# Two-layer hybrid transformer: pooling and attention mixers, dense and expert feed-forward

A Trainium2 kernel in Tile, and a series of changes to it. Each change is traced through the code, then its result is given.

The kernel keeps 256 tokens in `xs` and runs a mixer per layer, then a dense feed-forward block and a mixture of eight experts with two per token. TensorE multiplies F32R high and low halves that `split_evac` makes with a ScalarE copy and a VectorE subtraction. In `moe`, `route` ranks the logits, `Group` gathers tokens into slots by 0/1 masks `pm`, and `run` lays the work of wide (128-slot) and narrow (64-slot) jobs on numbered steps through `at` (before a step) and `then` (after it). PSUM banks come from three tags, `A` with 4 slots, `S` with 2 and `T` with 2, and SBUF tiles rotate by tag in the same way. Data dependences and the release of slots order the engines.

## The inputs

The reference program's inputs, by name, type and shape:

~~~text
x: float32 [1, 256, 1024]
norm_mix: float32 [2, 1024]
w_in: float32 [2, 1024, 2048]
w_pool: float32 [2, 4, 128, 128]
pool_scale: float32 [2, 512]
attn_gain: float32 [2, 512]
w_out: float32 [2, 1024, 1024]
norm_ffn: float32 [2, 1024]
ffn_wg: float32 [1, 1024, 2816]
ffn_wu: float32 [1, 1024, 2816]
ffn_wd: float32 [1, 2816, 1024]
w_router: float32 [1, 1024, 8]
moe_wg: float32 [1, 8, 1024, 3584]
moe_wu: float32 [1, 8, 1024, 3584]
moe_wd: float32 [1, 8, 3584, 1024]
final_norm: float32 [1024]
~~~

## The kernel

This version passes the check below. Parts that the changes do not touch are left out, as marked.

~~~python
from contextlib import ExitStack
import numpy as np
import concourse.bass as bass
import concourse.tile as tile
from concourse import mybir
from concourse.bass import ds
from concourse._compat import with_exitstack
F32 = mybir.dt.float32
F32R = mybir.dt.float32r
BF16 = mybir.dt.bfloat16
I32 = mybir.dt.int32
AF = mybir.ActivationFunctionType
ALU = mybir.AluOpType
EngineType = mybir.EngineType
AX = mybir.AxisListType
P = 128
SEQ = 256
NT = 2
D = 1024
NK = 8
DEPTH = 2
NH = 8
HD = 64
NG = 4
D_FF = 2816
NFU = D_FF // 256
NE = 8
D_FFE = 3584
NC_E = D_FFE // 512
EPS = 1e-6
NEG = -1e30
PIECE = 2048
VROW = NH * 65 + 64
PAD = 16
HALF = PIECE // 2
RAW_BUFS = 9
MORE_BUFS = 3
SPLIT_BUFS = 4
LOOKAHEAD = 2
WARM = 4, 5, 5
NO = NE - 1
NN = 3
HP = P // 2
WIDE_AHEAD = 3
G_MIX = 0
G_FFN = 16
G_POOL = 32
G_ATTN = 40
G_END = 48
C_ID = 0
C_GAIN = 128
C_CT = C_GAIN + G_END
C_BIAS = C_CT + 384
C_INV = C_BIAS + 384
C_TRI = C_INV + 64
C_TIE = C_TRI + 128
C_FIN = C_CT
C_IOTA = C_FIN + D
C_END = C_IOTA + 128
@with_exitstack
def hybrid_kernel(ctx: ExitStack, tc: tile.TileContext, x_d, cst_d, fin_d, router_d,
                  wpool_d, win_d, wout_d, ffn_d, moe_d, out_d):
    nc = tc.nc
    const = ctx.enter_context(tc.tile_pool(name="const", bufs=1))
    ring = ctx.enter_context(tc.tile_pool(name="ring", bufs=RAW_BUFS))
    small = ctx.enter_context(tc.tile_pool(name="small", bufs=2))
    work = ctx.enter_context(tc.tile_pool(name="work", bufs=2))
    ps = ctx.enter_context(tc.tile_pool(name="ps", bufs=2, space=bass.MemoryType.PSUM))
    xs = const.tile([P, NT, D], F32, name="xs")
    cst = const.tile([P, C_END], F32, name="cst")
    router = const.tile([P, NK, NE], F32, name="router")
# ... lines 72 to 75 left out
    junk = const.tile([P, 512], BF16, name="junk")
    half = const.tile([P, 1], F32, name="half")
# ... lines 78 to 81 left out
    def nm(s):
        uid[0] += 1
        return f"{s}_{uid[0]}"
    def bank(tag, bufs):
        return ps.tile([P, 512], F32, tag=tag, name=nm("ps" + tag), bufs=bufs)
    def bank_a():
        return bank("A", 4)
    def bank_s():
        return bank("S", 2)
    def bank_t():
        return bank("T", 2)
    more = []
    oneb = None
    turn = [0]
    def raw_tile():
        i = turn[0]
        turn[0] += 1
        if more and i % (RAW_BUFS + MORE_BUFS) >= RAW_BUFS:
            return more[0].tile([P, PIECE], F32, tag="more", name=nm("raw"), bufs=MORE_BUFS)
        return ring.tile([P, PIECE], F32, tag="raw", name=nm("raw"), bufs=RAW_BUFS)
    class Split:
        def __init__(self, src, whole=True, dmas=1):
            self.raw = raw_tile()
            n = PIECE // dmas
            for i in range(dmas):
                nc.sync.dma_start(self.raw[:, i * n:(i + 1) * n], src[..., i * n:(i + 1) * n])
            self.parts = [None, None]
            if whole:
                for i in range(2):
                    self.part(i)
        def part(self, i):
            hi = ring.tile([P, HALF], F32R, tag="hi", name=nm("hi"), bufs=SPLIT_BUFS)
            lo = ring.tile([P, HALF], F32R, tag="lo", name=nm("lo"), bufs=SPLIT_BUFS)
            v = self.raw[:, i * HALF:(i + 1) * HALF]
            nc.scalar.activation(hi, v, AF.Copy)
            nc.vector.tensor_tensor(lo, v, hi.bitcast(F32), op=ALU.subtract)
            self.parts[i] = (hi, lo)
        def at(self, c0, n):
            i, c = divmod(c0, HALF)
            return tuple(v[:, c:c + n] for v in self.parts[i])
    stage = Split
    def mm3(out, x, w, first, last, x_moves=False):
        for i, (a, b) in enumerate(((x[0], w[0]), (x[1], w[0]), (x[0], w[1]))):
            lhs, rhs = (b, a) if x_moves else (a, b)
            nc.tensor.matmul(out, lhs, rhs, start=first and i == 0, stop=last and i == 2)
    def sumsq(ss, i, src, n):
        nc.scalar.activation(junk, src, AF.Square, scale=n ** -0.5, accum_out=ss[:, i:i + 1])
    def rstd_to(out, ss, parts):
        mean = small.tile([P, 1], F32, tag="mean", name=nm("mean"), bufs=4)
        if parts == 2:
            nc.vector.tensor_scalar(mean, ss[:, 0:1], ss[:, 1:2], EPS, op0=ALU.add, op1=ALU.add)
        else:
            nc.vector.tensor_scalar(mean, ss[:, 0:1], EPS, None, op0=ALU.add)
        nc.gpsimd.tensor_tensor(out, mean, half, op=ALU.pow)
    def new_ss():
        return small.tile([P, 2], F32, tag="ss", name=nm("ss"), bufs=4)
    def split_evac(*parts):
        for hi, lo, src, g in parts:
            if g is None:
                nc.scalar.activation(hi, src, AF.Copy)
            else:
                nc.scalar.activation(hi, src, AF.Copy, scale=g)
        for hi, lo, src, g in parts:
            if g is None:
                nc.vector.tensor_tensor(lo, src, hi.bitcast(F32), op=ALU.subtract)
            else:
                nc.vector.scalar_tensor_tensor(lo, src, g, hi.bitcast(F32), op0=ALU.mult, op1=ALU.subtract)
    def gain(base, k):
        return gains[:, base + k:base + k + 1]
    def turned(src, nk, hi, lo, k0, t, gbase):
        for kb in range(0, nk, 4):
            pt = bank_t()
            for k in range(4):
                nc.tensor.transpose(pt[:, k * P:(k + 1) * P], src[:, (kb + k) * P:(kb + k + 1) * P], ident)
            for k in range(4):
                split_evac((hi[:, k0 + kb + k, t * P:(t + 1) * P], lo[:, k0 + kb + k, t * P:(t + 1) * P],
                            pt[:, k * P:(k + 1) * P], gain(gbase, kb + k)))
    def idle(bank, n):
        for _ in range(n):
            nc.tensor.matmul(bank[:, P:512], oneb, oneb.unsqueeze(1).to_broadcast([P, 3, P]), start=True, stop=True)
    class Norm:
        def __init__(self):
            self.r = small.tile([P, NT], F32, tag="r", name=nm("r"), bufs=2)
        def of(self, t):
            return self.r[:, t:t + 1]
        def add(self, t, acc, prev):
            for nb in range(2):
                v = xs[:, t, nb * 512:(nb + 1) * 512]
                if prev is None:
                    nc.vector.tensor_tensor(v, v, acc[nb, t], op=ALU.add)
                else:
                    nc.vector.scalar_tensor_tensor(v, acc[nb, t], prev.of(t), v, op0=ALU.mult, op1=ALU.add)
        def stats(self, t):
            ss = new_ss()
            for nb in range(2):
                sumsq(ss, nb, xs[:, t, nb * 512:(nb + 1) * 512], D)
            rstd_to(self.of(t), ss, 2)
        def spread(self, pool):
            bank = bank_t()
            one = pool.tile([P, P], F32, tag="one", name=nm("one"), bufs=1)
            nc.gpsimd.memset(one, 1.0)
            for t in range(NT):
                diag = pool.tile([P, P], F32, tag="diag", name=nm("diag"), bufs=2)
                nc.vector.tensor_scalar(diag, ident, self.of(t), None, op0=ALU.mult)
                nc.tensor.matmul(bank[:, t * P:(t + 1) * P], one, diag, start=True, stop=True)
            bc = pool.tile([P, SEQ], F32, tag="rbc", name=nm("rbc"), bufs=1)
            nc.vector.tensor_copy(bc, bank[:, 0:SEQ])
            return bc.unsqueeze(1).to_broadcast([P, 2, SEQ])
    def tok(hi, lo, k, t):
        return hi[:, k, t * P:(t + 1) * P], lo[:, k, t * P:(t + 1) * P]
    def hpair(pool):
        return (pool.tile([P, NK, SEQ], F32R, tag="hh", name=nm("hh"), bufs=2),
                pool.tile([P, NK, SEQ], F32R, tag="hl", name=nm("hl"), bufs=2))
    def mixer(l, pool, norm, hh, hl, early=None):
        wpool = pool.tile([P, NG, P], F32, tag="wpool", name=nm("wpool"), bufs=1)
        va = pool.tile([P, NT, VROW], F32, tag="va", name=nm("va"), bufs=1)
        nc.gpsimd.memset(va, 1.0)
        up = pool.tile([P, NG, PAD + SEQ], F32, tag="up", name=nm("up"), bufs=1)
        nc.gpsimd.memset(up[:, :, 0:PAD], 0.0)
        qT = pool.tile([P, 4, SEQ], F32, tag="qT", name=nm("qT"), bufs=1)
        kT = pool.tile([P, 4, SEQ], F32, tag="kT", name=nm("kT"), bufs=1)
        def proj_t(piece, evac):
            w = stage(win_d[l, piece])
            pb = bank_a()
            for cb in range(2):
                for k in range(NK):
                    mm3(pb[:, cb * 256:(cb + 1) * 256], (hh[:, k, :], hl[:, k, :]), w.at(k * 256 + cb * P, P),
                        k == 0, k == NK - 1, x_moves=True)
            evac(pb.rearrange("p (c t) -> p c t", c=2))
        def scores(h):
            r0 = (h % 2) * HD
            q = qT[r0:r0 + HD, h // 2, :]
            k = kT[r0:r0 + HD, h // 2, :]
            sb = bank_s()
            nc.tensor.matmul(sb[:, 0:384], identb, biasb, start=True, stop=False)
            nc.tensor.matmul(sb[:, 128:384], q[:, P:SEQ], k, start=False, stop=False)
            nc.tensor.matmul(sb[:, 0:128], q[:, 0:P], k[:, 0:P], start=False, stop=True)
            m = small.tile([P, 2], F32, tag="m", name=nm("m"), bufs=4)
            nc.vector.tensor_reduce(m[:, 0:1], sb[:, 0:128], axis=AX.X, op=ALU.max)
            nc.vector.tensor_reduce(m[:, 1:2], sb[:, 128:384], axis=AX.X, op=ALU.max)
            nm_ = small.tile([P, 2], F32, tag="nm", name=nm("nm"), bufs=4)
            nc.vector.tensor_tensor(nm_, m, negr, op=ALU.mult)
            p = pool.tile([P, 512], F32, tag="p", name=nm("p"), bufs=4)
            nc.scalar.activation(p[:, 0:128], sb[:, 0:128], AF.Exp, bias=nm_[:, 0:1], scale=norm.of(0))
            nc.scalar.activation(p[:, 128:384], sb[:, 128:384], AF.Exp, bias=nm_[:, 1:2], scale=norm.of(1))
            return p
        wv = early or [stage(win_d[l, i]) for i in range(2)]
        if l == 0:
            nc.sync.dma_start(cst[:, C_CT:C_END], cst_d[:, C_CT:C_END])
            nc.sync.dma_start(router, router_d)
        nc.sync.dma_start(wpool, wpool_d[l])
        for t in range(NT):
            vb = bank_a()
            for i in range(2):
                for k in range(4):
                    kk = 4 * i + k
                    mm3(vb, tok(hh, hl, kk, t), wv[i].at(k * 512, 512), kk == 0, kk == NK - 1)
            nc.scalar.activation(va[:, t, 0:NH * 65].rearrange("p (h c) -> p h c", c=65)[:, :, 0:HD],
                                 vb.rearrange("p (h c) -> p h c", c=HD), AF.Copy, scale=norm.of(t))
        identb = pool.tile([P, P], BF16, tag="identb", name=nm("identb"), bufs=1)
        nc.vector.tensor_copy(identb, ident)
        biasb = pool.tile([P, 384], BF16, tag="biasb", name=nm("biasb"), bufs=1)
        nc.vector.tensor_copy(biasb, cst[:, C_BIAS:C_BIAS + 384])
        negr = small.tile([P, NT], F32, tag="negr", name=nm("negr"), bufs=2)
        nc.vector.tensor_scalar(negr, norm.r, -1.0, None, op0=ALU.mult)
        rbc = norm.spread(pool)
        probs = []
        for hb in range(2):
            proj_t(2 + 2 * hb, lambda v: nc.scalar.activation(qT[:, 2 * hb:2 * hb + 2, :], v, AF.Copy, scale=HD ** -0.5))
            proj_t(3 + 2 * hb, lambda v: nc.vector.tensor_tensor(kT[:, 2 * hb:2 * hb + 2, :], v, rbc, op=ALU.mult))
            for h in range(4 * hb, 4 * hb + 4):
                probs.append(scores(h))
        y = [pool.tile([P, D], F32, tag="xn", name=nm("y"), bufs=2) for t in range(NT)]
        for h in range(NH):
            pt = bank_t()
            for j in range(3):
                src = probs[h][:, (0, 128, 256)[j]:(0, 128, 256)[j] + P]
                nc.tensor.transpose(pt[:, j * P:(j + 1) * P], src, ident)
            pm = pool.tile([P, 384], F32, tag="pm", name=nm("pm"), bufs=2)
            nc.vector.tensor_tensor(pm, pt[:, 0:384], cst[:, C_CT:C_CT + 384], op=ALU.mult)
            pv = bank_s()
            nc.tensor.matmul(pv[:, 0:P], pm[:, 0:P], va[:, 0, h * 65:h * 65 + P], start=True, stop=True)
            nc.tensor.matmul(pv[:, P:2 * P], pm[:, P:2 * P], va[:, 0, h * 65:h * 65 + P], start=True, stop=False)
            nc.tensor.matmul(pv[:, P:2 * P], pm[:, 2 * P:3 * P], va[:, 1, h * 65:h * 65 + P], start=False, stop=True)
            rd = small.tile([P, 2], F32, tag="rd", name=nm("rd"), bufs=4)
            pvt = pv[:, 0:2 * P].rearrange("p (t c) -> p t c", t=NT)
# ... lines 268 to 273 left out
        def y_part(k0, t, src, gbase):
            part = y[t][:, k0 * P:k0 * P + 512]
            ss = new_ss()
            sumsq(ss, 0, src, 512)
            r = small.tile([P, 1], F32, tag="ry", name=nm("ry"), bufs=4)
            rstd_to(r, ss, 1)
            nc.vector.tensor_scalar(part, src, r, None, op0=ALU.mult)
            turned(part, 4, yh, yl, k0, t, gbase)
        for g2 in range(2):
# ... lines 283 to 285 left out
            for step in range(2 * g2 + 2):
# ... lines 287 to 289 left out
                nxt = pool.tile([P, 2, PAD + SEQ], F32, tag=f"win{step % 2}", name=nm("win"), bufs=1)
# ... lines 291 to 297 left out
                head = pool.tile([P, PAD], F32, tag="head", name=nm("head"), bufs=2)
# ... lines 299 to 306 left out
        def out_proj(kh, nb, t, w):
            for k in range(4):
                kk = 4 * kh + k
                mm3(acc[nb, t], tok(yh, yl, kk, t), w.at(k * 512, 512), kk == 4, kk == 3)
# ... lines 311 to 322 left out
    def dense_ffn(l, i, pool, norm, hh, hl):
        acc = {(nb, t): bank_a() for t in range(NT) for nb in range(2)}
        def gated(a, ub):
            nc.vector.tensor_tensor(a, a, ub, op=ALU.mult)
            return a
        def a_tile(n):
            return work.tile([P, 512], F32, tag="a", name=nm("a"), bufs=2)[:, 0:n]
        def parted(a):
            ah = pool.tile([P, 512], F32R, tag="p", name=nm("ah"), bufs=4)
            al = pool.tile([P, 512], F32R, tag="p", name=nm("al"), bufs=4)
            split_evac((ah, al, a, None))
            return ah, al
# ... lines 335 to 365 left out
        def down_part(j, parts, w, t):
            for kk in range(2):
                c = kk * 256 + t * P
                for nb in range(2):
                    mm3(acc[nb, t], (parts[0][:, c:c + P], parts[1][:, c:c + P]), w.at(kk * D + nb * 512, 512),
                        j == 0 and kk == 0, j == NFU - 1 and kk == 1)
# ... lines 372 to 383 left out
    def handover(pool, gbase, acc=None, close=None, prev=None):
        norm = Norm()
        hh, hl = hpair(pool)
        for t in range(NT):
            if close is not None:
                close(t)
                norm.add(t, acc, prev)
            turned(xs[:, t, :], NK, hh, hl, 0, t, gbase)
            norm.stats(t)
        return norm, hh, hl
    def moe(l, pool, acc, close):
        hnh = pool.tile([P, NT, D], F32R, tag="hnh", name="hnh", bufs=1)
        hnl = pool.tile([P, NT, D], F32R, tag="hnl", name="hnl", bufs=1)
        logits = pool.tile([P, NT, NE], F32, tag="logits", name="logits", bufs=1)
        sel = pool.tile([P, NT, NE], BF16, tag="sel", name="sel", bufs=1)
        tie = cst[:, C_TIE:C_TIE + 64].rearrange("p (e j) -> p e j", j=NE)
        norm = Norm()
        grouter = pool.tile([P, NK, NE], F32, tag="grouter", name="grouter", bufs=1)
        nc.vector.tensor_tensor(grouter, router, gains[:, G_FFN + l * NK:G_FFN + (l + 1) * NK].unsqueeze(2)
                                .to_broadcast([P, NK, NE]), op=ALU.mult)
        nonlocal oneb
        trib = pool.tile([P, P], BF16, tag="trib", name="trib", bufs=1)
        nc.gpsimd.tensor_copy(trib, cst[:, C_TRI:C_TRI + P])
        oneb = pool.tile([P, P], BF16, tag="oneb", name="oneb", bufs=1)
        nc.gpsimd.memset(oneb, 1.0)
        def route(t):
            xn = xs[:, t, :]
            lb = bank_s()
            for kb in range(0, NK, 4):
                pt = bank_t()
                for k in range(4):
                    nc.tensor.transpose(pt[:, k * P:(k + 1) * P], xn[:, (kb + k) * P:(kb + k + 1) * P], ident)
                hk = work.tile([P, 512], F32, tag="a", name=nm("hk"), bufs=2)
                if kb:
                    nc.vector.tensor_copy(hk, pt)
                else:
                    nc.scalar.activation(hk, pt, AF.Copy)
                for k in range(4):
                    nc.tensor.matmul(lb[:, 0:NE], hk[:, k * P:(k + 1) * P], grouter[:, kb + k, :],
                                     start=kb + k == 0, stop=kb + k == NK - 1)
            norm.stats(t)
            nc.vector.tensor_scalar(logits[:, t, :], lb[:, 0:NE], norm.of(t), None, op0=ALU.mult)
            if t:
                idle(lb, WARM[0])
            shape = [P, NE, NE]
            l_e = logits[:, t, :].unsqueeze(2).to_broadcast(shape)
            l_j = logits[:, t, :].unsqueeze(1).to_broadcast(shape)
            gt = pool.tile(shape, F32, tag="gt", name=nm("gt"), bufs=2)
            eq = pool.tile(shape, F32, tag="eq", name=nm("eq"), bufs=2)
            nc.vector.tensor_tensor(eq, l_j, l_e, op=ALU.is_equal)
            nc.vector.tensor_tensor(gt, l_j, l_e, op=ALU.is_gt)
            nc.vector.tensor_tensor(eq, eq, tie, op=ALU.mult)
            nc.vector.tensor_tensor(gt, gt, eq, op=ALU.add)
            rank = pool.tile([P, NE], F32, tag="rank", name=nm("rank"), bufs=2)
            nc.vector.tensor_reduce(rank, gt, axis=AX.X, op=ALU.add)
            nc.vector.tensor_scalar(sel[:, t, :], rank, 1.5, None, op0=ALU.is_lt)
            split_evac((hnh[:, t, :], hnl[:, t, :], xn, norm.of(t)))
        for t in range(NT):
            close(t)
            norm.add(t, acc, None)
            route(t)
        cb = bank_s()
        nc.tensor.matmul(cb[:, 0:8], trib, sel[:, 0, :], start=True, stop=True)
        idle(cb, WARM[1])
        nc.tensor.matmul(cb[:, 8:16], oneb, sel[:, 0, :], start=True, stop=False)
        nc.tensor.matmul(cb[:, 8:16], trib, sel[:, 1, :], start=False, stop=True)
        idle(cb, WARM[2])
        slot = pool.tile([P, NT, NE], F32, tag="slot", name="slot", bufs=1)
        nc.vector.tensor_tensor(slot, sel, cb[:, 0:16].rearrange("p (t e) -> p t e", e=NE), op=ALU.mult)
        class Group:
            def __init__(self, wide, narrow=None):
                self.wide, self.narrow = wide, narrow
                self.n = P if narrow is None else P + HP
                self.pm = pool.tile([P, NT, 2 * P], F32R, tag="pm", name=nm("pm"), bufs=2)
                self.banks = {}
                wide.group, wide.col = self, 0
                wide.xg = [pool.tile([P, NK, P], F32R, tag=tag, name=nm(tag), bufs=2) for tag in ("xh", "xl")]
                if narrow is not None:
                    narrow.group, narrow.col = self, 1
                    narrow.xg = pool.tile([P, NK, HP], F32, tag="xs", name=nm("xn"), bufs=2)
            def mask(self, i):
                t, col = i % NT, i // NT
                if col == 0:
                    nc.vector.tensor_scalar(self.pm[:, t, 0:P], cst[:, C_IOTA:C_IOTA + P], self.wide.slot_col(t),
                                            None, op0=ALU.is_equal)
                elif self.narrow is not None:
                    nc.vector.tensor_scalar(self.pm[:, t, P:2 * P].rearrange("p (b s) -> p b s", b=2),
                                            cst[:, C_IOTA:C_IOTA + HP].unsqueeze(1).to_broadcast([P, 2, HP]),
                                            self.narrow.slot_col(t), None, op0=ALU.is_equal)
            def gather(self, j):
                bank = self.banks[j] = bank_t()
                for i in range(2):
                    k = 2 * j + i
                    n = 0
                    for part in (hnh, hnl):
                        for t in range(NT):
                            nc.tensor.matmul(bank[:, i * 256:i * 256 + self.n], part[:, t, k * P:(k + 1) * P],
                                             self.pm[:, t, 0:self.n], start=n == 0, stop=n == 3)
                            n += 1
            def evac(self, j):
                bank = self.banks.pop(j)
                parts = []
                for i in range(2):
                    k = 2 * j + i
                    g = gain(G_FFN + l * NK, k)
                    parts.append((self.wide.xg[0][:, k, :], self.wide.xg[1][:, k, :], bank[:, i * 256:i * 256 + P], g))
                    if self.narrow is not None:
                        nc.scalar.activation(self.narrow.xg[:, k, :], bank[:, i * 256 + P:i * 256 + P + HP], AF.Copy,
                                             scale=g)
                split_evac(*parts)
        class Job:
            def __init__(self, src, slot_col, gate_col):
                self.src, self.slot_col, self.gate_col = src, slot_col, gate_col
                self.y = None
                self.banks = {}
            def turn_mask(self):
                self.tb = bank_t()
                for t in range(NT):
                    nc.tensor.transpose(self.tb[:, t * P:(t + 1) * P],
                                        self.group.pm[:, t, self.col * P:(self.col + 1) * P].bitcast(F32), ident)
            def evac_mask(self):
                self.pT = pool.tile([P, NT * P], F32R, tag=self.kind + "pT", name=nm("pT"), bufs=1)
                nc.scalar.activation(self.pT, self.tb[:, 0:NT * P], AF.Copy)
            def evac_y(self, nb):
                yh = pool.tile([P, 512], F32R, tag="ah", name=nm("yh"), bufs=2)
                yl = pool.tile([P, 512], F32R, tag="al", name=nm("yl"), bufs=2)
                split_evac((yh, yl, self.y[nb], None))
                self.yp[nb] = yh, yl
            def add(self, nb, t):
                xv = xs[:, t, nb * 512:(nb + 1) * 512]
                nc.vector.scalar_tensor_tensor(xv, self.banks.pop((nb, t)), self.gate_col(t), xv, op0=ALU.mult, op1=ALU.add)
        class Wide(Job):
            kind = "w"
            splits = True
            def start(self):
                self.y = [bank_s() for nb in range(2)]
                self.yp = {}
            def evac(self, nb):
                self.evac_y(nb)
            def scatter(self, nb, t):
                b = self.banks[nb, t] = bank_s()
                for i in range(2):
                    nc.tensor.matmul(b, self.pT[:, t * P:(t + 1) * P], self.yp[nb][i], start=i == 0, stop=i == 1)
        class Narrow(Job):
            kind = "n"
            splits = False
            def start(self):
                self.y = [bank_a()]
                self.yp = {}
            def evac(self, nb):
                if nb == 0:
                    self.evac_y(0)
            def scatter(self, nb, t):
                b = self.banks[nb, t] = bank_a()
                rows = slice(nb * HP, (nb + 1) * HP)
                for i in range(2):
                    nc.tensor.matmul(b, self.pT[rows, t * P:(t + 1) * P], self.yp[0][i][rows, :], start=i == 0, stop=i == 1)
        class Chunk:
            def __init__(self, job, c):
                self.job, self.c = job, c
                self.n = 512 if job.splits else 256
            def silu(self):
                self.a = work.tile([P, 512], F32, tag="a", name=nm("a"), bufs=2)[:, 0:self.n]
                nc.scalar.activation(self.a, self.g[:, 0:self.n], AF.Silu)
            def gate_up(self):
                nc.vector.tensor_tensor(self.a, self.a, self.u[:, 0:self.n], op=ALU.mult)
            def turn(self):
                self.tb = bank_t()
                for j in range(self.n // P):
                    nc.tensor.transpose(self.tb[:, j * P:(j + 1) * P], self.a[:, j * P:(j + 1) * P], ident)
            def evac(self):
                if self.job.splits:
                    self.ah = pool.tile([P, 512], F32R, tag="ah", name=nm("ah"), bufs=2)
                    self.al = pool.tile([P, 512], F32R, tag="al", name=nm("al"), bufs=2)
                    split_evac((self.ah, self.al, self.tb, None))
                else:
                    self.aT = pool.tile([P, 256], F32, tag="aT", name=nm("aT"), bufs=1)
                    nc.vector.tensor_copy(self.aT, self.tb[:, 0:256])
# ... lines 562 to 590 left out
        def run(items, gathers):
# ... lines 592 to 600 left out
            before, after = {}, {}
            def at(s, f, *a):
                before.setdefault(s, []).append((f, a))
            def then(s, f, *a):
                after.setdefault(s, []).append((f, a))
            for n, ch in enumerate(chunks):
                b, nx, job = base[n], base[n + 1], ch.job
                final = n == len(chunks) - 1
                if ch.c == 3:
                    then(b + 1, job.turn_mask)
                    at(b + 2, job.evac_mask)
                at(b + 4, ch.silu)
                at(b + 8, ch.gate_up)
                if final:
                    then(b + 9, ch.turn)
                    at(b + 10, ch.evac)
                else:
                    then(nx - 1 if n else nx + 3, ch.turn)
                    at(nx + 5, ch.evac)
                if ch.c == NC_E - 1 and not final:
                    e0 = base[n + 2]
                    for i in range(4):
                        if job.splits:
                            nb, t = divmod(i, 2)
                            s = e0 + 1 + i
                        else:
                            t, nb = divmod(i, 2)
                            s = e0 + 2 + t
                        if i % 2 == 0:
                            at(e0 + i, job.evac, i // 2)
                        then(s, job.scatter, nb, t)
                        at(e0 + 3 + i, job.add, nb, t)
                if (job, ch.c) in gathers:
                    make = gathers[job, ch.c]
                    made = []
                    for i in range(4):
                        at(b + i, lambda i=i, made=made, make=make: (made or made.append(make()), made[0].mask(i)))
                    for j in range(4):
                        then(b + 7 + j, lambda j=j, made=made: made[0].gather(j))
                        at(b + 8 + j, lambda j=j, made=made: made[0].evac(j))
            pieces = {}
            def fetch(s):
                kind, n, h = steps[s]
                if h % 2 == 0:
                    i = {"g": 0, "u": 2, "d": 4}[kind] + h // 2
                    pieces[s] = pieces[s + 1] = Split(chunks[n].job.src(chunks[n].c, i), whole=False)
                if chunks[n].job.splits:
                    pieces[s].part(h % 2)
            for s in range(LOOKAHEAD):
# ... lines 650 to 671 left out
            for t in range(NT):
                for nb in range(2):
                    job.scatter(nb, t)
                    job.add(nb, t)
                final_stats(t)
        first = Wide(lambda c, i: moe_d[0, c, i], lambda t: slot[:, t, 0:1], lambda t: gate[:, t, 0:1])
        g0 = Group(first)
        for i in range(NT):
            g0.mask(i)
        for j in range(NK // 2):
            g0.gather(j)
            g0.evac(j)
        nb_ = bank_t()
        for t in range(NT):
            nc.tensor.matmul(nb_[:, 0:NE], oneb, sel[:, t, :], start=t == 0, stop=t == NT - 1)
        counts = pool.tile([P, NE], F32, tag="counts", name="counts", bufs=1)
        nc.vector.tensor_copy(counts, nb_[:, 0:NE])
        shape7 = [P, NO, NO]
        c_e = counts[:, 1:NE].unsqueeze(2).to_broadcast(shape7)
        c_j = counts[:, 1:NE].unsqueeze(1).to_broadcast(shape7)
        less = pool.tile(shape7, F32, tag="less", name="less", bufs=1)
        same = pool.tile(shape7, F32, tag="same", name="same", bufs=1)
# ... lines 694 to 697 left out
        order = pool.tile([P, NO], F32, tag="order", name="order", bufs=1)
        nc.vector.tensor_reduce(order, less, axis=AX.X, op=ALU.add)
        iota0 = pool.tile([P, NO], F32, tag="iota0", name="iota0", bufs=1)
        nc.vector.tensor_scalar(iota0, cst[:, C_IOTA:C_IOTA + NO], -1.0, None, op0=ALU.add)
        place = pool.tile(shape7, F32, tag="place", name="place", bufs=1)
        nc.vector.tensor_tensor(place, order.unsqueeze(1).to_broadcast(shape7), iota0.unsqueeze(2).to_broadcast(shape7),
                                op=ALU.is_equal)
        def placed(out, v):
            tmp = pool.tile(shape7, F32, tag="placed", name=nm("placed"), bufs=2)
            nc.vector.tensor_tensor(tmp, place, v.unsqueeze(1).to_broadcast(shape7), op=ALU.mult)
            nc.vector.tensor_reduce(out, tmp, axis=AX.X, op=ALU.add)
        which = pool.tile([P, NO], F32, tag="which", name="which", bufs=1)
        placed(which, cst[:, C_IOTA:C_IOTA + NO])
        which_i = pool.tile([P, NO], I32, tag="which_i", name="which_i", bufs=1)
        nc.vector.tensor_copy(which_i, which)
        slot_o = pool.tile([P, NT, NO], F32, tag="slot_o", name="slot_o", bufs=1)
        for t in range(NT):
            placed(slot_o[:, t, :], slot[:, t, 1:NE])
        gate = pool.tile([P, NT, NE], F32, tag="gate", name="gate", bufs=1)
        mx = pool.tile([P, NT], F32, tag="mx", name="mx", bufs=1)
        nc.vector.tensor_reduce(mx, logits, axis=AX.X, op=ALU.max)
        dif = pool.tile([P, NT, NE], F32, tag="dif", name="dif", bufs=1)
        nc.vector.tensor_tensor(dif, logits, mx.unsqueeze(2).to_broadcast([P, NT, NE]), op=ALU.subtract)
        nc.scalar.activation(dif, dif, AF.Exp)
        nc.vector.tensor_tensor(dif, dif, sel, op=ALU.mult)
        den = pool.tile([P, NT], F32, tag="den", name="den", bufs=1)
        nc.vector.tensor_reduce(den, dif, axis=AX.X, op=ALU.add)
        rden = pool.tile([P, NT], F32, tag="rden", name="rden", bufs=1)
        nc.vector.reciprocal(rden, den)
        nc.vector.tensor_tensor(gate, dif, rden.unsqueeze(2).to_broadcast([P, NT, NE]), op=ALU.mult)
        gate_o = pool.tile([P, NT, NO], F32, tag="gate_o", name="gate_o", bufs=1)
        for t in range(NT):
            placed(gate_o[:, t, :], gate[:, t, 1:NE])
        room = pool.tile([P, NE], F32, tag="room", name="room", bufs=1)
        nc.vector.memset(room[:, 0:1], float(P))
        nc.vector.tensor_scalar(room[:, 1:NE], order, NN - 0.5, float(HP - P), op0=ALU.is_lt, op1=ALU.mult)
        nc.vector.tensor_scalar(room[:, 1:NE], room[:, 1:NE], float(P), None, op0=ALU.add)
        for t in range(NT):
            nc.vector.tensor_tensor(slot[:, t, 1:NE], slot[:, t, 1:NE], room[:, 1:NE], op=ALU.subtract)
        nc.vector.tensor_tensor(counts, counts, room, op=ALU.subtract)
        nc.vector.tensor_scalar(counts, counts, 0.0, None, op0=ALU.max)
        most = pool.tile([P, 1], F32, tag="most", name="most", bufs=1)
        nc.vector.tensor_reduce(most, counts, axis=AX.X, op=ALU.max)
        most_i = pool.tile([P, 1], I32, tag="most_i", name="most_i", bufs=1)
        nc.vector.tensor_copy(most_i, most)
        nc.gpsimd.dma_start(fin, fin_d.partition_broadcast(P))
        def ordered(kind, r):
            held = []
            def src(c, i):
                if not held:
                    held.append(nc.values_load(which_i[0:1, r:r + 1], engines=[EngineType.SP], min_val=1, max_val=NE - 1,
                                               skip_runtime_bounds_check_because="the place of one of seven experts"))
                return moe_d[ds(held[0], 1), c, i].rearrange("a p d -> p (a d)")
            return kind(src, lambda t: slot_o[:, t, r:r + 1], lambda t: gate_o[:, t, r:r + 1])
# ... lines 752 to 768 left out
        with tc.If(n_most > 0):
            nc.vector.tensor_scalar(slot[:, :, 0], slot[:, :, 0], float(P), None, op0=ALU.subtract)
            with tc.For_i(0, NE) as e:
                cnt = small.tile([P, 1], I32, tag="cnt", name="cnt")
# ... lines 773 to 775 left out
                with tc.If(n_e > 0):
                    sg_ = small.tile([P, 2, NT], F32, tag="slot_gate", name="slot_gate")
                    for t in range(NT):
                        nc.vector.tensor_copy(sg_[:, 0, t:t + 1], slot[:, t, ds(e, 1)])
                        nc.vector.tensor_copy(sg_[:, 1, t:t + 1], gate[:, t, ds(e, 1)])
                    job = Wide(lambda c, i: moe_d[ds(e, 1), c, i].rearrange("a p d -> p (a d)"),
                               lambda t: sg_[:, 0, t:t + 1], lambda t: sg_[:, 1, t:t + 1])
                    over = Group(job)
                    for i in range(NT):
                        over.mask(i)
                    for j in range(NK // 2):
                        over.gather(j)
                        over.evac(j)
                    run([(job, c) for c in range(NC_E)], {})
            for t in range(NT):
                final_stats(t)
    fin = cst[:, C_FIN:C_FIN + D]
    rfin = const.tile([P, NT], F32, name="rfin")
    def final_stats(t):
        ss = new_ss()
        for nb in range(2):
            sumsq(ss, nb, xs[:, t, nb * 512:(nb + 1) * 512], D)
        rstd_to(rfin[:, t:t + 1], ss, 2)
    with tc.tile_pool(name="dense", bufs=2) as pool:
# ... lines 800 to 808 left out
    with tc.tile_pool(name="moe", bufs=2, reuse_waits="tile") as pool, \
            tc.tile_pool(name="more", bufs=MORE_BUFS, reuse_waits="tile") as extra:
        more.append(extra)
        moe(1, pool, acc, close)
    with tc.tile_pool(name="fin", bufs=4) as pool:
        for t in range(NT):
            for nb in range(2):
                cols = slice(nb * 512, (nb + 1) * 512)
                o = pool.tile([P, 512], F32, tag="o", name=nm("o"))
# ... lines 818 to 820 left out
def _constants():
    c = np.zeros((P, C_END), np.float32)
    i = np.arange(P)
    c[:, C_ID:C_ID + P] = np.eye(P)
    def mult(q, k):
        d = q - k
        n = (d <= 128).astype(np.int64) + (d % 4 == 0) + (d % 16 == 0)
        return np.where(d >= 0, n, 0)
    for j, (q0, k0) in enumerate(((0, 0), (P, 0), (P, P))):
        m = mult(q0 + i[:, None], k0 + i[None, :])
        c[:, C_CT + j * P:C_CT + (j + 1) * P] = m.T
        c[:, C_BIAS + j * P:C_BIAS + (j + 1) * P] = np.where(m > 0, 0.0, NEG)
    c[:, C_IOTA:C_IOTA + P] = i + 1
    c[:, C_TRI:C_TRI + P] = i[:, None] <= i[None, :]
    e = np.arange(NE)
    c[:, C_TIE:C_TIE + 64] = (e[None, :] < e[:, None]).reshape(-1)
    for g in range(NG):
        c[:, C_INV + g * PAD:C_INV + (g + 1) * PAD] = 1.0 / np.minimum(np.arange(PAD) + 1, 2 << g)
    return c
def _by_k(w, k0, nk, c0, ncol):
    return w[k0 * P:(k0 + nk) * P, c0:c0 + ncol].reshape(nk, P, ncol).transpose(1, 0, 2).reshape(P, nk * ncol)
def _layout(a):
    f = {n: np.asarray(v) for n, v in a.items()}
# ... lines 844 to 882 left out
def kernel(**inputs):
# ... lines 884 to 887 left out
    for name, v in _layout(inputs).items():
        v = np.ascontiguousarray(v)
        arrays[f"in_{name}"] = v
        args.append(nc.dram_tensor(f"in_{name}", v.shape, mybir.dt.from_np(v.dtype), kind="ExternalInput").ap())
    args.append(nc.dram_tensor("out", (SEQ, D), F32, kind="ExternalOutput").ap())
# ... lines 893 to 897 left out
~~~

## The check

Each version is built for the chip and then run in the instruction-level simulator with its race detector on. The run must end, and the outputs must be finite and agree with the reference within bounds. A version can fail by a data race (a PSUM bank conflict among them), a semaphore race, a deadlock, NaN or inf, wrong values, a read of memory that it has not written, or a refusal by the build. The simulator fills memory that was never written with NaN and refuses most reads of bytes that still belong to an earlier tile. Tile gives a tile its slot at its first write; tiles of one tag take their slots in the order in which the code first writes them, while other ready work may be reordered; a deadlock over slots is found when the kernel is built.

## Change 1, to the kernel above

~~~diff
--- before.py
+++ after.py
@@ -615,20 +615,15 @@
                     then(b + 9, ch.turn)
                     at(b + 10, ch.evac)
                 else:
-                    then(nx - 1 if n else nx + 3, ch.turn)
+                    then(nx + 3, ch.turn)
                     at(nx + 5, ch.evac)
                 if ch.c == NC_E - 1 and not final:
                     e0 = base[n + 2]
                     for i in range(4):
-                        if job.splits:
-                            nb, t = divmod(i, 2)
-                            s = e0 + 1 + i
-                        else:
-                            t, nb = divmod(i, 2)
-                            s = e0 + 2 + t
-                        if i % 2 == 0:
-                            at(e0 + i, job.evac, i // 2)
-                        then(s, job.scatter, nb, t)
+                        nb, t = divmod(i, 2)
+                        if t == 0:
+                            at(e0 + 2 * nb, job.evac, nb)
+                        then(e0 + 1 + i, job.scatter, nb, t)
                         at(e0 + 3 + i, job.add, nb, t)
                 if (job, ch.c) in gathers:
                     make = gathers[job, ch.c]
~~~

The change puts each non-final chunk's `turn` at `nx + 3` whatever `n` is, and gives narrow jobs the same `evac`, `scatter` and `add` steps as wide ones. Two things are to be checked: whether every narrow `scatter` finds a free bank of tag `A` in write order, and whether each later `turn` has its bank of tag `T` and an intact `self.a`.

For a narrow job, `evac(0)` still stands at `e0`, and `evac(1)` does nothing because `Narrow.evac` acts only on `nb == 0`. `evac_y(0)` is the last reader of `self.y[0]` and frees that bank of tag `A`. The four scatters take one bank each after steps `e0 + 1` to `e0 + 4`, and `add` empties them at `e0 + 3` to `e0 + 6` in the same `(nb, t)` order. Two are alive at most; the old steps reached three after `e0 + 3`. Beside them stand `self.g` and `self.u` of the running chunk, since `silu` and `gate_up` have read those of the earlier one. Two and two fit four slots.

For chunks after the first, `turn` at `nx - 1` already followed `gate_up` at `b + 8`; `nx + 3` is four steps later. It precedes the next `silu` at `nx + 4`, which takes the other of two `a` slots, so `self.a` is intact. Its `T` bank lives from `nx + 3` to `nx + 5`, between `turn_mask` (`nx + 1` to `nx + 2`) and the gathers from `nx + 7`. Chunk 0 is unchanged.

Verdict: it passes the check.

Result: the version passed the check.

## Change 2, to the kernel above

This one passes the check and is taken as given; a later change starts from it.

~~~diff
--- before.py
+++ after.py
@@ -455,6 +455,7 @@
                 self.wide, self.narrow = wide, narrow
                 self.n = P if narrow is None else P + HP
                 self.pm = pool.tile([P, NT, 2 * P], F32R, tag="pm", name=nm("pm"), bufs=2)
+                self.rslot = pool.tile([P, 2], F32, tag="rslot", name=nm("rslot"), bufs=3)
                 self.banks = {}
                 wide.group, wide.col = self, 0
                 wide.xg = [pool.tile([P, NK, P], F32R, tag=tag, name=nm(tag), bufs=2) for tag in ("xh", "xl")]
@@ -491,6 +492,15 @@
                         nc.scalar.activation(self.narrow.xg[:, k, :], bank[:, i * 256 + P:i * 256 + P + HP], AF.Copy,
                                              scale=g)
                 split_evac(*parts)
+            def gather_scale(self):
+                self.rb = bank_t()
+                for col in range(1 if self.narrow is None else 2):
+                    for t in range(NT):
+                        nc.tensor.matmul(self.rb[:, col:col + 1], self.pm[:, t, col * P:(col + 1) * P].bitcast(F32),
+                                         norm.of(t), start=t == 0, stop=t == NT - 1)
+            def evac_scale(self):
+                n = 1 if self.narrow is None else 2
+                nc.vector.tensor_copy(self.rslot[:, 0:n], self.rb[:, 0:n])
         class Job:
             def __init__(self, src, slot_col, gate_col):
                 self.src, self.slot_col, self.gate_col = src, slot_col, gate_col
~~~

## Change 3, on top of change 1

~~~diff
--- before.py
+++ after.py
@@ -37,7 +37,6 @@
 MORE_BUFS = 3
 SPLIT_BUFS = 4
 LOOKAHEAD = 2
-WARM = 4, 5, 5
 NO = NE - 1
 NN = 3
 HP = P // 2
@@ -401,7 +400,6 @@
         grouter = pool.tile([P, NK, NE], F32, tag="grouter", name="grouter", bufs=1)
         nc.vector.tensor_tensor(grouter, router, gains[:, G_FFN + l * NK:G_FFN + (l + 1) * NK].unsqueeze(2)
                                 .to_broadcast([P, NK, NE]), op=ALU.mult)
-        nonlocal oneb
         trib = pool.tile([P, P], BF16, tag="trib", name="trib", bufs=1)
         nc.gpsimd.tensor_copy(trib, cst[:, C_TRI:C_TRI + P])
         oneb = pool.tile([P, P], BF16, tag="oneb", name="oneb", bufs=1)
@@ -419,12 +417,14 @@
                 else:
                     nc.scalar.activation(hk, pt, AF.Copy)
                 for k in range(4):
-                    nc.tensor.matmul(lb[:, 0:NE], hk[:, k * P:(k + 1) * P], grouter[:, kb + k, :],
+                    nc.tensor.matmul(lb[0:NE, 0:P], grouter[:, kb + k, :], hk[:, k * P:(k + 1) * P],
                                      start=kb + k == 0, stop=kb + k == NK - 1)
             norm.stats(t)
-            nc.vector.tensor_scalar(logits[:, t, :], lb[:, 0:NE], norm.of(t), None, op0=ALU.mult)
-            if t:
-                idle(lb, WARM[0])
+            lt = pool.tile([NE, P], F32, tag="lt", name=nm("lt"), bufs=2)
+            nc.vector.tensor_copy(lt, lb[0:NE, 0:P])
+            lb2 = bank_s()
+            nc.tensor.transpose(lb2[:, 0:NE], lt, ident[0:NE, 0:NE])
+            nc.vector.tensor_scalar(logits[:, t, :], lb2[:, 0:NE], norm.of(t), None, op0=ALU.mult)
             shape = [P, NE, NE]
             l_e = logits[:, t, :].unsqueeze(2).to_broadcast(shape)
             l_j = logits[:, t, :].unsqueeze(1).to_broadcast(shape)
@@ -437,17 +437,15 @@
             rank = pool.tile([P, NE], F32, tag="rank", name=nm("rank"), bufs=2)
             nc.vector.tensor_reduce(rank, gt, axis=AX.X, op=ALU.add)
             nc.vector.tensor_scalar(sel[:, t, :], rank, 1.5, None, op0=ALU.is_lt)
-            split_evac((hnh[:, t, :], hnl[:, t, :], xn, norm.of(t)))
+            split_evac((hnh[:, t, :], hnl[:, t, :], xn, None))
         for t in range(NT):
             close(t)
             norm.add(t, acc, None)
             route(t)
         cb = bank_s()
         nc.tensor.matmul(cb[:, 0:8], trib, sel[:, 0, :], start=True, stop=True)
-        idle(cb, WARM[1])
         nc.tensor.matmul(cb[:, 8:16], oneb, sel[:, 0, :], start=True, stop=False)
         nc.tensor.matmul(cb[:, 8:16], trib, sel[:, 1, :], start=False, stop=True)
-        idle(cb, WARM[2])
         slot = pool.tile([P, NT, NE], F32, tag="slot", name="slot", bufs=1)
         nc.vector.tensor_tensor(slot, sel, cb[:, 0:16].rearrange("p (t e) -> p t e", e=NE), op=ALU.mult)
         class Group:
@@ -455,6 +453,7 @@
                 self.wide, self.narrow = wide, narrow
                 self.n = P if narrow is None else P + HP
                 self.pm = pool.tile([P, NT, 2 * P], F32R, tag="pm", name=nm("pm"), bufs=2)
+                self.rslot = pool.tile([P, 2], F32, tag="rslot", name=nm("rslot"), bufs=3)
                 self.banks = {}
                 wide.group, wide.col = self, 0
                 wide.xg = [pool.tile([P, NK, P], F32R, tag=tag, name=nm(tag), bufs=2) for tag in ("xh", "xl")]
@@ -491,11 +490,22 @@
                         nc.scalar.activation(self.narrow.xg[:, k, :], bank[:, i * 256 + P:i * 256 + P + HP], AF.Copy,
                                              scale=g)
                 split_evac(*parts)
+            def gather_scale(self):
+                self.rb = bank_t()
+                for col in range(1 if self.narrow is None else 2):
+                    for t in range(NT):
+                        nc.tensor.matmul(self.rb[:, col:col + 1], self.pm[:, t, col * P:(col + 1) * P].bitcast(F32),
+                                         norm.of(t), start=t == 0, stop=t == NT - 1)
+            def evac_scale(self):
+                n = 1 if self.narrow is None else 2
+                nc.vector.tensor_copy(self.rslot[:, 0:n], self.rb[:, 0:n])
         class Job:
             def __init__(self, src, slot_col, gate_col):
                 self.src, self.slot_col, self.gate_col = src, slot_col, gate_col
                 self.y = None
                 self.banks = {}
+            def scale(self):
+                return self.group.rslot[:, self.col:self.col + 1]
             def turn_mask(self):
                 self.tb = bank_t()
                 for t in range(NT):
@@ -544,7 +554,7 @@
                 self.n = 512 if job.splits else 256
             def silu(self):
                 self.a = work.tile([P, 512], F32, tag="a", name=nm("a"), bufs=2)[:, 0:self.n]
-                nc.scalar.activation(self.a, self.g[:, 0:self.n], AF.Silu)
+                nc.scalar.activation(self.a, self.g[:, 0:self.n], AF.Silu, scale=self.job.scale())
             def gate_up(self):
                 nc.vector.tensor_tensor(self.a, self.a, self.u[:, 0:self.n], op=ALU.mult)
             def turn(self):
@@ -633,6 +643,8 @@
                     for j in range(4):
                         then(b + 7 + j, lambda j=j, made=made: made[0].gather(j))
                         at(b + 8 + j, lambda j=j, made=made: made[0].evac(j))
+                    then(b + 11, lambda made=made: made[0].gather_scale())
+                    at(b + 12, lambda made=made: made[0].evac_scale())
             pieces = {}
             def fetch(s):
                 kind, n, h = steps[s]
@@ -676,6 +688,8 @@
         for j in range(NK // 2):
             g0.gather(j)
             g0.evac(j)
+        g0.gather_scale()
+        g0.evac_scale()
         nb_ = bank_t()
         for t in range(NT):
             nc.tensor.matmul(nb_[:, 0:NE], oneb, sel[:, t, :], start=t == 0, stop=t == NT - 1)
@@ -719,6 +733,7 @@
         nc.vector.tensor_reduce(den, dif, axis=AX.X, op=ALU.add)
         rden = pool.tile([P, NT], F32, tag="rden", name="rden", bufs=1)
         nc.vector.reciprocal(rden, den)
+        nc.vector.tensor_tensor(rden, rden, norm.r, op=ALU.mult)
         nc.vector.tensor_tensor(gate, dif, rden.unsqueeze(2).to_broadcast([P, NT, NE]), op=ALU.mult)
         gate_o = pool.tile([P, NT, NO], F32, tag="gate_o", name="gate_o", bufs=1)
         for t in range(NT):
@@ -781,6 +796,8 @@
                     for j in range(NK // 2):
                         over.gather(j)
                         over.evac(j)
+                    over.gather_scale()
+                    over.evac_scale()
                     run([(job, c) for c in range(NC_E)], {})
             for t in range(NT):
                 final_stats(t)
~~~

The change drops the `idle` matmuls, computes router logits transposed, keeps `hnh` and `hnl` unnormalised, and applies the norm through `rslot` in `silu` and through `gate`. Two things are to be checked: whether `evac_scale` writes each `rslot` before its first `silu` and keeps it until the last, and whether the two scalings together restore exactly the factor taken from `hnh` and `hnl`.

`gather_scale` multiplies the 0/1 masks in `pm` by `norm.of(t)` and sums over both `t`, so each row of `rb` holds the factor r of the token in that slot; the narrow half of `pm` repeats its 64 slots, as its rows do. `g0` and `over` call `evac_scale` before `run`. Inside `run`, `xg` is complete at `b + 11` and `rslot` at `b + 12`, while a job's first `silu` comes four steps after its first gate step, which reads `xg`. The write therefore comes first. Two `xh` slots limit the groups with unread wide input to two, two `xs` slots do the same for narrow input, and the third `rslot` slot covers a narrow partner still running. `rb` takes its `T` bank after `evac(3)` has freed one.

`hnh` plus `hnl` is now x, and gather and gain are linear, so gate and up products each lack r once. `silu` computes Silu(r·g). Down and scatter are linear, so `rden` times `norm.r` gives the up side its r through `gate`, from which `gate_o` and `slot_gate` are copied. The logits are the same sums, transposed back by `ident[0:NE, 0:NE]` before `norm.of(t)`. Both factors return exactly once.

Verdict: it passes the check.

Result: the version passed the check.

## Change 4, on top of change 2

~~~diff
--- before.py
+++ after.py
@@ -437,17 +437,15 @@
             rank = pool.tile([P, NE], F32, tag="rank", name=nm("rank"), bufs=2)
             nc.vector.tensor_reduce(rank, gt, axis=AX.X, op=ALU.add)
             nc.vector.tensor_scalar(sel[:, t, :], rank, 1.5, None, op0=ALU.is_lt)
-            split_evac((hnh[:, t, :], hnl[:, t, :], xn, norm.of(t)))
+            split_evac((hnh[:, t, :], hnl[:, t, :], xn, None))
         for t in range(NT):
             close(t)
             norm.add(t, acc, None)
             route(t)
         cb = bank_s()
         nc.tensor.matmul(cb[:, 0:8], trib, sel[:, 0, :], start=True, stop=True)
-        idle(cb, WARM[1])
         nc.tensor.matmul(cb[:, 8:16], oneb, sel[:, 0, :], start=True, stop=False)
         nc.tensor.matmul(cb[:, 8:16], trib, sel[:, 1, :], start=False, stop=True)
-        idle(cb, WARM[2])
         slot = pool.tile([P, NT, NE], F32, tag="slot", name="slot", bufs=1)
         nc.vector.tensor_tensor(slot, sel, cb[:, 0:16].rearrange("p (t e) -> p t e", e=NE), op=ALU.mult)
         class Group:
@@ -506,6 +504,8 @@
                 self.src, self.slot_col, self.gate_col = src, slot_col, gate_col
                 self.y = None
                 self.banks = {}
+            def scale(self):
+                return self.group.rslot[:, self.col:self.col + 1]
             def turn_mask(self):
                 self.tb = bank_t()
                 for t in range(NT):
~~~

The change splits `xn` into `hnh` and `hnl` without the factor `norm.of(t)`, removes the two `idle` calls on `cb`, and adds a method `Job.scale`. Two things are to be checked: whether `cb[:, 0:16]` holds the same sums without the `idle` matmuls, and whether the norm factor still reaches the gate and up products of every expert.

Columns 0 to 7 of `cb` receive one matmul with `start=True, stop=True`; columns 8 to 15 are opened by `oneb` with `sel[:, 0, :]` and closed by `trib` with `sel[:, 1, :]`. The removed `idle` calls wrote only `bank[:, P:512]`, and `slot` reads `cb[:, 0:16]`. The second `start=True` clears status bits and no data, as the page "PSUM — Partial Sum Buffer" of the Trainium skill states, so the finished columns stay. The sums are the same.

With `None` as its gain, `split_evac` makes `hnh` plus `hnl` equal to x instead of r·x, where r is `norm.of(t)`. From there, `gather` multiplies by the 0/1 mask `pm`, and `evac` by the gain of the feature. `silu` calls `AF.Silu` without a scale, `gate_up` multiplies by u, and `gate` is `dif` times `rden`, a share of the softmax with no r in it.

`gather_scale`, `evac_scale` and `Job.scale` would carry r, but nothing calls them. Only the logits still have it. Every expert's down product takes Silu(g)·u where Silu(r·g)·(r·u) belongs, and the output takes wrong values.

Verdict: it gives wrong values.

Result: the version gave wrong values.

~~~text
output 0 (1, 256, 1024): relative error 4.913e-01 (under 2e-2 is asked for); farthest at (0, 91, 124): 1.7483521699905396 for -0.7388916015625
~~~

## Change 5, on top of change 3

~~~diff
--- before.py
+++ after.py
@@ -90,7 +90,6 @@
     def bank_t():
         return bank("T", 2)
     more = []
-    oneb = None
     turn = [0]
     def raw_tile():
         i = turn[0]
@@ -155,9 +154,6 @@
             for k in range(4):
                 split_evac((hi[:, k0 + kb + k, t * P:(t + 1) * P], lo[:, k0 + kb + k, t * P:(t + 1) * P],
                             pt[:, k * P:(k + 1) * P], gain(gbase, kb + k)))
-    def idle(bank, n):
-        for _ in range(n):
-            nc.tensor.matmul(bank[:, P:512], oneb, oneb.unsqueeze(1).to_broadcast([P, 3, P]), start=True, stop=True)
     class Norm:
         def __init__(self):
             self.r = small.tile([P, NT], F32, tag="r", name=nm("r"), bufs=2)
@@ -504,8 +500,6 @@
                 self.src, self.slot_col, self.gate_col = src, slot_col, gate_col
                 self.y = None
                 self.banks = {}
-            def scale(self):
-                return self.group.rslot[:, self.col:self.col + 1]
             def turn_mask(self):
                 self.tb = bank_t()
                 for t in range(NT):
@@ -554,7 +548,7 @@
                 self.n = 512 if job.splits else 256
             def silu(self):
                 self.a = work.tile([P, 512], F32, tag="a", name=nm("a"), bufs=2)[:, 0:self.n]
-                nc.scalar.activation(self.a, self.g[:, 0:self.n], AF.Silu, scale=self.job.scale())
+                nc.scalar.activation(self.a, self.g[:, 0:self.n], AF.Silu)
             def gate_up(self):
                 nc.vector.tensor_tensor(self.a, self.a, self.u[:, 0:self.n], op=ALU.mult)
             def turn(self):
~~~

The change removes the outer `oneb`, the function `idle` and the method `Job.scale`, and calls Silu in `silu` without a scale operand. Two things are to be checked: whether every remaining use of `oneb` resolves to the tile made in `moe`, and whether `self.g` carries the norm factor when Silu reads it.

In the version it starts from, `nonlocal oneb` is gone, so the assignment `oneb = pool.tile(...)` already makes a local of `moe`. The first matmul into `cb[:, 8:16]` and the matmuls into `nb_` stand in `moe` and read that tile. The outer `oneb = None` was read only by `idle`, and no call of `idle` is left. Removing both changes no instruction.

In that version `split_evac((hnh[:, t, :], hnl[:, t, :], xn, None))` keeps the tokens unnormalised. `gather` applies the 0/1 masks and `evac` the feature gain, so `self.g` and `self.u` both lack the token's factor r. Two places put it back: the scale operand of Silu, read from `rslot`, and `rden` times `norm.r`, which enters `gate` and `gate_o`.

The second place remains and supplies r once, for the up product. The first is removed: `evac_scale` still writes `rslot`, but nothing reads it, and Silu now takes g where r·g belongs. Silu is not linear, so no factor behind it can make this good. Each expert's share is built from r·u·Silu(g) instead of r·u·Silu(r·g), and the output is wrong.

Verdict: it gives wrong values.

Result: the version gave wrong values.

~~~text
output 0 (1, 256, 1024): relative error 2.218e-01 (under 2e-2 is asked for); farthest at (0, 91, 124): 0.3413945138454437 for -0.7388916015625
~~~

## Change 6, on top of change 3

~~~diff
--- before.py
+++ after.py
@@ -90,7 +90,6 @@
     def bank_t():
         return bank("T", 2)
     more = []
-    oneb = None
     turn = [0]
     def raw_tile():
         i = turn[0]
@@ -155,9 +154,6 @@
             for k in range(4):
                 split_evac((hi[:, k0 + kb + k, t * P:(t + 1) * P], lo[:, k0 + kb + k, t * P:(t + 1) * P],
                             pt[:, k * P:(k + 1) * P], gain(gbase, kb + k)))
-    def idle(bank, n):
-        for _ in range(n):
-            nc.tensor.matmul(bank[:, P:512], oneb, oneb.unsqueeze(1).to_broadcast([P, 3, P]), start=True, stop=True)
     class Norm:
         def __init__(self):
             self.r = small.tile([P, NT], F32, tag="r", name=nm("r"), bufs=2)
@@ -207,23 +203,25 @@
                     mm3(pb[:, cb * 256:(cb + 1) * 256], (hh[:, k, :], hl[:, k, :]), w.at(k * 256 + cb * P, P),
                         k == 0, k == NK - 1, x_moves=True)
             evac(pb.rearrange("p (c t) -> p c t", c=2))
-        def scores(h):
-            r0 = (h % 2) * HD
-            q = qT[r0:r0 + HD, h // 2, :]
-            k = kT[r0:r0 + HD, h // 2, :]
-            sb = bank_s()
-            nc.tensor.matmul(sb[:, 0:384], identb, biasb, start=True, stop=False)
-            nc.tensor.matmul(sb[:, 128:384], q[:, P:SEQ], k, start=False, stop=False)
-            nc.tensor.matmul(sb[:, 0:128], q[:, 0:P], k[:, 0:P], start=False, stop=True)
-            m = small.tile([P, 2], F32, tag="m", name=nm("m"), bufs=4)
-            nc.vector.tensor_reduce(m[:, 0:1], sb[:, 0:128], axis=AX.X, op=ALU.max)
-            nc.vector.tensor_reduce(m[:, 1:2], sb[:, 128:384], axis=AX.X, op=ALU.max)
-            nm_ = small.tile([P, 2], F32, tag="nm", name=nm("nm"), bufs=4)
-            nc.vector.tensor_tensor(nm_, m, negr, op=ALU.mult)
-            p = pool.tile([P, 512], F32, tag="p", name=nm("p"), bufs=4)
-            nc.scalar.activation(p[:, 0:128], sb[:, 0:128], AF.Exp, bias=nm_[:, 0:1], scale=norm.of(0))
-            nc.scalar.activation(p[:, 128:384], sb[:, 128:384], AF.Exp, bias=nm_[:, 1:2], scale=norm.of(1))
-            return p
+        def scores(h0):
+            banks = [bank_s() for i in range(2)]
+            for q0, k1 in ((P, SEQ), (0, P)):
+                for i in range(2):
+                    q, k = (v[i * HD:(i + 1) * HD, h0 // 2, :] for v in (qT, kT))
+                    nc.tensor.matmul(banks[i][:, P - q0:P - q0 + k1], q[:, q0:q0 + P], k[:, 0:k1], start=True, stop=True)
+            for i in range(2):
+                sb = banks[i]
+                s = pool.tile([P, 384], F32, tag="s", name=nm("s"), bufs=2)
+                m = small.tile([P, 2], F32, tag="m", name=nm("m"), bufs=4)
+                for j, c in enumerate((slice(0, 256), slice(256, 384))):
+                    nc.vector.tensor_tensor_reduce(s[:, c], sb[:, c], cst[:, C_BIAS:C_BIAS + 384][:, c], 1.0, NEG,
+                                                   ALU.add, ALU.max, m[:, j:j + 1])
+                nm_ = small.tile([P, 2], F32, tag="nm", name=nm("nm"), bufs=4)
+                nc.vector.tensor_tensor(nm_, m, negr, op=ALU.mult)
+                p = pool.tile([P, 512], F32, tag="p", name=nm("p"), bufs=4)
+                nc.scalar.activation(p[:, 0:256], s[:, 0:256], AF.Exp, bias=nm_[:, 0:1], scale=norm.of(1))
+                nc.scalar.activation(p[:, 256:384], s[:, 256:384], AF.Exp, bias=nm_[:, 1:2], scale=norm.of(0))
+                probs.append(p)
         wv = early or [stage(win_d[l, i]) for i in range(2)]
         if l == 0:
             nc.sync.dma_start(cst[:, C_CT:C_END], cst_d[:, C_CT:C_END])
@@ -237,24 +235,21 @@
                     mm3(vb, tok(hh, hl, kk, t), wv[i].at(k * 512, 512), kk == 0, kk == NK - 1)
             nc.scalar.activation(va[:, t, 0:NH * 65].rearrange("p (h c) -> p h c", c=65)[:, :, 0:HD],
                                  vb.rearrange("p (h c) -> p h c", c=HD), AF.Copy, scale=norm.of(t))
-        identb = pool.tile([P, P], BF16, tag="identb", name=nm("identb"), bufs=1)
-        nc.vector.tensor_copy(identb, ident)
-        biasb = pool.tile([P, 384], BF16, tag="biasb", name=nm("biasb"), bufs=1)
-        nc.vector.tensor_copy(biasb, cst[:, C_BIAS:C_BIAS + 384])
         negr = small.tile([P, NT], F32, tag="negr", name=nm("negr"), bufs=2)
-        nc.vector.tensor_scalar(negr, norm.r, -1.0, None, op0=ALU.mult)
+        for t in range(NT):
+            nc.vector.tensor_scalar(negr[:, 1 - t:2 - t], norm.of(t), -1.0, None, op0=ALU.mult)
         rbc = norm.spread(pool)
         probs = []
         for hb in range(2):
             proj_t(2 + 2 * hb, lambda v: nc.scalar.activation(qT[:, 2 * hb:2 * hb + 2, :], v, AF.Copy, scale=HD ** -0.5))
             proj_t(3 + 2 * hb, lambda v: nc.vector.tensor_tensor(kT[:, 2 * hb:2 * hb + 2, :], v, rbc, op=ALU.mult))
-            for h in range(4 * hb, 4 * hb + 4):
-                probs.append(scores(h))
+            for h in range(4 * hb, 4 * hb + 4, 2):
+                scores(h)
         y = [pool.tile([P, D], F32, tag="xn", name=nm("y"), bufs=2) for t in range(NT)]
         for h in range(NH):
             pt = bank_t()
             for j in range(3):
-                src = probs[h][:, (0, 128, 256)[j]:(0, 128, 256)[j] + P]
+                src = probs[h][:, (256, 0, 128)[j]:(256, 0, 128)[j] + P]
                 nc.tensor.transpose(pt[:, j * P:(j + 1) * P], src, ident)
             pm = pool.tile([P, 384], F32, tag="pm", name=nm("pm"), bufs=2)
             nc.vector.tensor_tensor(pm, pt[:, 0:384], cst[:, C_CT:C_CT + 384], op=ALU.mult)
@@ -839,9 +834,10 @@
         n = (d <= 128).astype(np.int64) + (d % 4 == 0) + (d % 16 == 0)
         return np.where(d >= 0, n, 0)
     for j, (q0, k0) in enumerate(((0, 0), (P, 0), (P, P))):
+        b = C_BIAS + (256, 0, 128)[j]
         m = mult(q0 + i[:, None], k0 + i[None, :])
         c[:, C_CT + j * P:C_CT + (j + 1) * P] = m.T
-        c[:, C_BIAS + j * P:C_BIAS + (j + 1) * P] = np.where(m > 0, 0.0, NEG)
+        c[:, b:b + P] = np.where(m > 0, 0.0, NEG)
     c[:, C_IOTA:C_IOTA + P] = i + 1
     c[:, C_TRI:C_TRI + P] = i[:, None] <= i[None, :]
     e = np.arange(NE)
~~~

The change removes `idle` and the outer `oneb`, computes `scores` for two heads at a time, adds the bias in `tensor_tensor_reduce`, and puts the second query block first. Two things are to be checked: whether `C_BIAS`, `negr`, `norm.of` and the `probs` slices agree on that column order, and whether the matmuls fill all columns 0 to 383 of each bank that are read.

`C_BIAS` now holds query block 1 in columns 0 to 255 and query block 0 in 256 to 383, through `(256, 0, 128)[j]`. `negr[:, 1 - t:2 - t]` puts the negated `norm.of(1)` in column 0, which meets `m[:, 0:1]` of columns 0 to 255. The two Exp calls take `norm.of(1)` and `norm.of(0)` in that order, and the transposes read `probs` at 256, 0 and 128. The column order agrees everywhere.

Each bank gets two matmuls at `P - q0:P - q0 + k1`. For `(P, SEQ)` this is 0 to 256. For `(0, P)` it is 128 to 256, because `P - q0` is then 128. Columns 256 to 383 receive no matmul, and the bias matmul that used to cover all 384 columns is gone.

The second matmul also overwrites columns 128 to 255 with block 0's scores, since it has `start=True`. That is a second fault, but those columns are written, so reading `slice(0, 256)` raises nothing. The next `tensor_tensor_reduce` reads `sb[:, 256:384]` of a tile from `bank_s`, and no instruction has written those columns of the tile.

Verdict: it reads memory that it has not written, or goes out of bounds.

Result: the version read memory that it had not written, or went out of bounds.

~~~text
RuntimeError: Attempt to read data for psum tensor psS_47_370 (id: 10) accessed memory that's uninitialized
~~~
